# A change to a kernel

A Trainium2 kernel in raw Bass. Each change is traced through the code before it is run; then its result is given, and at the end why.

## The inputs

From the reference program:

~~~python
D_MODEL = 1024
BATCH = 1
SEQ = 128
DEPTH = 1
DEC_BATCH = 1
DEC_SEQ = 512
PAST_LEN = 128
GRID_W = 64
EPS = 1e-6
HY_CH = 512
HY_SHORT = 3
HY_EMB = 33
HY_FILT_HID = 64
HY_MIN_DECAY = math.log(1e-2) / 1.5
HY_MAX_DECAY = math.log(1e-2) / 0.3
GLA_HEADS = 4
GLA_DK = 64
GLA_DV = 128
GLA_KEY = GLA_HEADS * GLA_DK
GLA_VAL = GLA_HEADS * GLA_DV
GLA_RANK = 16
GLA_GATE_NORM = 16.0
GLA_CHUNK = 64
MIX_W = HY_CH + GLA_VAL
IN_COLS = 3 * HY_CH + 2 * GLA_KEY + 2 * GLA_VAL + 2 * GLA_RANK
PEER_HEADS = 8
PEER_NKEYS = 128
PEER_EXPERTS = PEER_NKEYS * PEER_NKEYS
PEER_DQ = 256
PEER_TOPK = 16
PEER_BLOCK = 128
kernel_name = "hyena_gla_peer_diffusion_step"
~~~

The reference program's inputs, by name, type and shape:

~~~text
x_prompt: float32 [1, 128, 1024]
x_sample: float32 [1, 512, 1024]
state_gla: float32 [1, 1, 2, 4, 64, 128]
c: float32 [1, 1024]
c_ctx: float32 [1024]
w_ada: float32 [1, 1024, 6144]
b_ada: float32 [1, 6144]
norm_pre1: float32 [1, 1024]
norm_post1: float32 [1, 1024]
norm_pre2: float32 [1, 1024]
norm_post2: float32 [1, 1024]
w_in: float32 [1, 1024, 3104]
hy_conv_w: float32 [1, 3, 1536]
hy_conv_b: float32 [1, 1536]
hf_w1: float32 [1, 33, 64]
hf_b1: float32 [1, 64]
hf_w2: float32 [1, 64, 64]
hf_b2: float32 [1, 64]
hf_w3: float32 [1, 64, 1024]
hf_freq: float32 [1, 64]
hy_bias: float32 [1, 512]
gla_w2_f: float32 [1, 16, 256]
gla_b_f: float32 [1, 256]
gla_w2_b: float32 [1, 16, 256]
gla_b_b: float32 [1, 256]
gla_norm: float32 [1, 128]
w_out: float32 [1, 1024, 1024]
peer_wq: float32 [1, 1024, 2048]
peer_keys: float32 [1, 8, 2, 128, 128]
peer_u: float32 [1, 16384, 1024]
peer_v: float32 [1, 16384, 1024]
~~~

## The kernel

This version passes the check below. Parts that the changes do not touch are left out, as marked.

~~~python
import math
from contextlib import ExitStack
import numpy as np
import concourse.bass as bass
from concourse import mybir
ALU = mybir.AluOpType
ACT = mybir.ActivationFunctionType
AX_X = mybir.AxisListType.X
F32 = mybir.dt.float32
F32R = mybir.dt.float32r
U32 = mybir.dt.uint32
P = 128
D = 1024
KD = D // P
LP, LS = 128, 512
T = LP + LS
NT = T // P
HY = 512
CT = HY // P
SHORT = 3
ROW = 64
EMB, HID = 33, 64
DK, DV, HEADS = 64, 128, 4
RANK = 16
GATE_NORM = 16.0
EPS = 1e-6
W_V, W_OG, W_QK, W_LR = 2048, 2560, 1536, 3072
PH, NKEYS, TOPK = 8, 128, 16
HP = 2 * PH
HK = PH * TOPK
NBLK = 128
KiB = 1024
NEG = -3.0e38
C_BADA = 0
# ... lines 35 to 38 left out
C_CW = C_POST2 + KD
C_CB = C_CW + SHORT * 3 * CT
C_HB = C_CB + 3 * CT
C_GB = C_HB + CT
C_ALL = C_GB + 4
NADA, NHYB = 12, 6
BLK_A = 48
TOK_BLK = 8
GRP = 4
KV_ORDER = [(0, "f"), (0, "b"), (1, "f"), (4, "b"), (2, "f"), (3, "b"), (3, "f"), (2, "b")]
def seq_of(tile):
    return 0 if tile == 0 else 1
def bass_hybrid_layer(nc, x, cvec, w_ada, w_in, w_out, w_q, cols, hfcols, hf_w1, hf_w2, hf_w3,
                      gla_w2, gnorm, state, keys_t, u_t, v_tab, zfeat, decay, tab_fwd, tab_inv, tab_p,
                      masks, ident_d, iota_d, out, out_state):
    a_dram = nc.dram_tensor("gelu_scratch", [NBLK, P, T], F32, kind="Internal").ap()
    g_dram = nc.dram_tensor("gate_scratch", [NBLK, P, T], F32, kind="Internal").ap()
    ctx = ExitStack()
    with ctx:
        base = 17 * KiB
        def at(name, kib, shape, dt=F32):
            return nc.alloc_sbuf_tensor_at(name, shape, dt, offset=int(base + kib * KiB))
        def sem(name):
            return ctx.enter_context(nc.semaphore(name))
# ... lines 63 to 76 left out
        zt = at("zt", 148, [P, NT, 512])
# ... lines 78 to 112 left out
        uhi = at("uhi", 96, [P, 2, KD, 128], F32R)
        ulo = at("ulo", 104, [P, 2, KD, 128], F32R)
        aout = at("aout", 112, [P, 4, T])
        eB = at("eB", 128, [P, 4, 128], F32R)
        eAh = at("eAh", 130, [P, 4, 128], F32R)
        eAl = at("eAl", 132, [P, 4, 128], F32R)
        gst = at("gst", 139, [P, 2, 128, 64])
        yacc = at("yacc", 28, [P, NT, D])
        whi = at("whi", 48, [P, 2, GRP, T], F32R)
# ... lines 122 to 129 left out
        def small(name, shape, dt=F32):
            n = int(np.prod(shape[1:])) * 4
            t = nc.alloc_sbuf_tensor_at(name, shape, dt, offset=base + place[0])
            place[0] += (n + 31) // 32 * 32
            return t
        ident = small("ident", [P, 128])
# ... lines 136 to 141 left out
        cs = small("cs", [P, KD, 2])
        cin = small("cin", [P, KD, 2])
        stat = small("stat", [P, 4, 24])
        er = small("er", [P, 4, NT])
        assert base + place[0] <= 229344, place
        w_lr = at("w_lr", 198, [P, KD, 2 * RANK])
        tabp = at("tabp", 199, [P, 4, 128])
        hbend = at("hbend", 201, [P, 4, NT])
        mask = at("mask", 201.25, [P, 2, 128])
        hfc = at("hfc", 202.25, [HID, 3])
        fw1 = at("fw1", 197, [EMB, HID])
        fw2 = at("fw2", 197.5, [HID, HID])
        zf = at("zf", 60, [EMB, T])
        ft = at("ft", 64, [HID, 2, T])
        gw2 = at("gw2", 183, [RANK, 512])
        gnrow = at("gnrow", 202.5, [P, 128])
        ones_m = at("ones_m", 36, [P, 128])
        st_out = at("st_out", 36.5, [P, 2, 2, 128])
        sval = at("sval", 28 + 10.5, [P, HP, 16])
        sidx = at("sidx", 128 - 1, [P, HP, 16], U32)
        selw = at("selw", 188, [P, NT, 3, HK])
        work = at("work", 198, [P, 6, HK])
        itopf = at("itopf", 201, [P, HP, 16])
        ps = ctx.enter_context(nc.psum_tensor("ps", [P, 8, 512], F32))
        psf = ps[:, :, :].rearrange("p b n -> p (b n)")
        order = ["fa_p", "fa_s", "fb_p", "fb_s"]
        order += [f"fc{t}{d}" for t in range(NT) for d in "fb"]
        order += [f"ada{i}" for i in range(4)]
        order += ["tr1_p0", "tr1_p1"] + [f"tr1_{k}" for k in range(KD)]
        order += [f"hy{c}{s}" for c in range(3 * CT) for s in "ps"]
        order += [f"kd{f}{d}" for f in range(NT) for d in "cs"]
        order += [f"v{t}" for t in range(NT)] + [f"og{t}" for t in range(NT)]
        order += [f"zt{t}" for t in range(NT)]
        order += [f"zd{f}{d}" for f in range(NT) for d in "cs"]
        order += [f"yi{c}{s}" for c in range(CT) for s in "ps"]
        order += [f"lr{d}{s}" for d in "fb" for s in "ps"]
        order += [f"qk{c}{s}" for c in range(4) for s in "ps"]
        order += [f"la{j}{s}" for j in range(4) for s in "ps"]
        order += [f"kT{c}" for c in range(NT)]
        order += [f"kv{c}{d}" for c, d in KV_ORDER]
        for c in range(NT):
            order += [f"at{c}0", f"at{c}1"] + ([f"o{c - 1}"] if c else [])
        order += [f"o{NT - 1}"]
        order += [f"ada{i}" for i in range(4, NADA)]
        order += [f"gr{g}{s}{h}" for g in range(2) for s in range(2) for h in range(2)]
        order += [f"ot{c}" for c in range(NT)]
        order += [f"mx{h}{t}" for h in range(2) for t in range(NT)]
# ... lines 189 to 196 left out
        bank_full = sem("bank_full")
        drained = [sem(f"drained{b}") for b in range(8)]
        def bank(u, a=0, b=512):
            return ps[:, unit[u] % 8, a:b]
        def wait_bank_free(eng, u):
            if unit[u] >= 8:
                eng.wait_ge(drained[unit[u] % 8], unit[u] // 8)
        def wait_unit(eng, u):
            eng.wait_ge(bank_full, unit[u] + 1)
        def drain_of(u):
            return drained[unit[u] % 8]
        def wait_drained(eng, u):
            eng.wait_ge(drained[unit[u] % 8], unit[u] // 8 + 1)
        ld_small = sem("ld_small")
# ... lines 211 to 220 left out
        w_landed = [sem(f"w_landed{i}") for i in range(3)]
        const_ready = sem("const_ready")
        cs_ready = sem("cs_ready")
        f_arg = sem("f_arg")
        f_sin = sem("f_sin")
        kpm_ready = sem("kpm_ready")
        ssq1 = sem("ssq1")
# ... lines 228 to 265 left out
        loads = []
# ... lines 267 to 271 left out
        def last_unit(l):
            kind, i = l
            if kind == "ada":
                return f"ada{i}"
            if kind == "out":
                return f"mx{i // 512}{NT - 1}"
            if kind == "q":
                return f"q{i // P + 3}s"
            return {0: "hy3s", 512: "hy7s", 1024: "hy11s", W_V: f"v{NT - 1}", W_OG: f"og{NT - 1}", W_QK: "qk3s"}[i]
        def wtile(l):
            return wring[:, wslot[l] % 3]
        def wait_w(eng, l):
            eng.wait_ge(w_landed[wslot[l] % 3], 16 * (wslot[l] // 3 + 1))
        scols = slice(LP, T)
        def seq_cols(s):
            return (0, LP) if s == "p" else (LP, T)
# ... lines 288 to 293 left out
        gelu_done = sem("gelu_done")
# ... lines 295 to 301 left out
        onehot_used = sem("onehot_used")
# ... lines 303 to 321 left out
        NU = len(order)
        NB_BODY_A, NB_BODY_B = 4, 2 * 64 // TOK_BLK
        IT_A, IT_B = BLK_A // NB_BODY_A, (NBLK - BLK_A) // NB_BODY_B
        assert IT_B * 2 * 64 == T
        IT_2 = NBLK // (2 * GRP)
        def loop(eng, n, body, *more):
            body(0, True, *more)
            with eng.Fori(1, n) as it:
                body(it, False, *more)
        block = ctx.enter_context(nc.Block())
        @block.sync
        def _(sp_):
            def small_load(dst, src, s):
                sp_.dma_start(dst, src).then_inc(s, 16)
# ... lines 336 to 343 left out
            def load_w(l):
                kind, i = l
                n = wslot[l]
                if n >= 3:
                    wait_unit(sp_, last_unit(loads[n - 3]))
                src, c0 = {"ada": (w_ada, 512 * i), "in": (w_in, i), "out": (w_out, i), "q": (w_q, i)}[kind]
                sp_.dma_start(wtile(l), src.rearrange("(k p) n -> p k n", p=P)[:, :, c0:c0 + 512]
                              ).then_inc(w_landed[n % 3], 16)
            load_w(loads[0])
            small_load(x_sb[:], x.rearrange("(t p) d -> p t d", p=P), ld_x)
            load_w(loads[1])
            load_w(loads[2])
            small_load(dec_sb[:], decay, ld_dec)
            small_load(tab[:], tab_fwd, ld_tab)
            small_load(tabp[:], tab_p, ld_tab)
            small_load(w_lr[:], w_in.rearrange("(k p) n -> p k n", p=P)[:, :, W_LR:W_LR + 2 * RANK], ld_lr)
            small_load(mask[:], masks, ld_lr)
            small_load(gnrow[:], gnorm.rearrange("(o e) -> o e", o=1).broadcast_to([P, DV]), ld_lr)
            small_load(iota[:], iota_d, ld_lr)
            for l in loads[3:12]:
                load_w(l)
            wait_unit(sp_, f"zd{NT - 1}s")
            small_load(tab[:], tab_inv, ld_tabi)
            sp_.wait_ge(y_ready, NT)
            small_load(gw2[:], gla_w2, ld_gw)
            small_load(s_cur[:], state, ld_state)
            for l in loads[12:18]:
                load_w(l)
            sp_.wait_ge(o_ready, NT)
            small_load(x_sb[:], x.rearrange("(t p) d -> p t d", p=P), ld_xr)
            small_load(keysT[:], keys_t, ld_keys)
            sp_.wait_ge(st_out_ready, 2)
            small_load(out_state.rearrange("o r (k h) d e -> (o h d) r k e", h=2), st_out[:], stored)
            for l in loads[18:]:
                load_w(l)
            def load_u(n, slot):
                sp_.dma_start(uraw[:, slot], u_t[bass.ds(n, 1)].rearrange("o p k e -> p (o k) e")
                              ).then_inc(u_landed[slot], 16)
            def store_a(n, slot):
                sp_.wait_ge(gelu_done, n + 1)
                sp_.dma_start(a_dram[bass.ds(n, 1)].rearrange("o p t -> p (o t)"), aout[:, slot]
                              ).then_inc(a_stored[slot], 16)
# ... lines 386 to 388 left out
            def step_a(it, first, b0, nb, last):
                for b in range(nb):
                    n = it * nb + b + b0
                    store_a(n, b % 4)
                    if not last:
                        sp_.wait_ge(uhi_ready, n + 1)
                        sp_.wait_ge(ulo_ready, n + 1)
                        load_u(n + 4, b % 4)
            loop(sp_, IT_A, lambda it, first: step_a(it, first, 0, NB_BODY_A, False))
            def step_b(it):
                for b in range(NB_BODY_B):
                    n = it * NB_BODY_B + b + BLK_A
                    store_a(n, b % 4)
                    sp_.wait_ge(uhi_ready, n + 1)
                    sp_.wait_ge(ulo_ready, n + 1)
                    if not (isinstance(it, int) and n + 4 >= NBLK):
                        load_u(n + 4, b % 4)
                    if b % 8 == 7:
                        half = b // 8
                        sp_.wait_ge(gate_staged, it * 32 + 16 * (half + 1))
                        sp_.dma_start(g_dram.rearrange("i p (c t) -> c p i t", t=64)[
                            bass.ds(it * 2 + half, 1)].rearrange("o p i t -> (o p) i t"), gst[:, half]
                            ).then_inc(g_stored[half], 16)
# ... lines 412 to 441 left out
        def _(pe):
            def rows(t):
                return slice(t * P, (t + 1) * P)
            def transposes(u, pieces):
                wait_bank_free(pe, u)
                for j, a in enumerate(pieces):
                    last = pe.transpose(bank(u, j * P, (j + 1) * P), a, ident[:])
                last.then_inc(bank_full, 1)
            def both(up, us, m, pieces, wait=None):
                wait_bank_free(pe, up)
                wait_bank_free(pe, us)
                n = len(pieces)
                for j, (w, ap, as_) in enumerate(pieces):
                    p_ = pe.matmul(bank(up, 0, LP)[0:m], w, ap, start=(j == 0), stop=(j == n - 1))
                    s_ = pe.matmul(bank(us)[0:m], w, as_, start=(j == 0), stop=(j == n - 1))
                    if j == n - 1:
                        p_.then_inc(bank_full, 1)
                s_.then_inc(bank_full, 1)
# ... lines 460 to 464 left out
            for t in range(NT):
                for j, d in enumerate("fb"):
                    u = f"fc{t}{d}"
                    wait_bank_free(pe, u)
                    pe.matmul(bank(u), fh[:, 1, rows(t)], fw3[:, j * HY:(j + 1) * HY], start=True, stop=True
                              ).then_inc(bank_full, 1)
            def ada(i):
                u = f"ada{i}"
                wait_w(pe, ("ada", i))
                wait_bank_free(pe, u)
                for c in range(4):
                    for k in range(KD):
                        last = pe.matmul(bank(u, 2 * c, 2 * c + 2), wtile(("ada", i))[:, k, c * P:(c + 1) * P],
                                         cs[:, k, :], start=(k == 0), stop=(k == KD - 1))
                last.then_inc(bank_full, 1)
            pe.wait_ge(cs_ready, 1)
            for i in range(4):
                ada(i)
            pe.wait_ge(ld_small, 16 * 3)
            pe.wait_ge(xn_ready, NT)
            for h in range(2):
# ... lines 486 to 498 left out
            def spectrum(name, a_c, a_s):
                for f in range(NT):
                    for j, (d, a) in enumerate((("c", a_c), ("s", a_s))):
                        u = f"{name}{f}{d}"
                        wait_bank_free(pe, u)
                        if f == 0:
                            last = pe.matmul(bank(u), tabp[:, j], a(0), start=True, stop=True)
                        else:
                            for t in range(4):
                                last = pe.matmul(bank(u), tab[:, t, j, (f - 1) * P:f * P], a(1 + t),
                                                 start=(t == 0), stop=(t == 3))
                        last.then_inc(bank_full, 1)
            spectrum("kd", lambda t: kp[:, t], lambda t: km[:, t])
            for name, l in (("v", ("in", W_V)), ("og", ("in", W_OG))):
                wait_w(pe, l)
                for t in range(NT):
                    u = f"{name}{t}"
                    wait_bank_free(pe, u)
                    for k in range(KD):
                        last = pe.matmul(bank(u), hT[:, k, rows(t)], wtile(l)[:, k, :], start=(k == 0), stop=(k == KD - 1))
                    last.then_inc(bank_full, 1)
            pe.wait_ge(z_ready, CT)
            for t in range(NT):
                transposes(f"zt{t}", [z[:, c, rows(t)] for c in range(CT)])
            for t in range(NT):
                wait_drained(pe, f"zt{t}")
            spectrum("zd", lambda t: zt[:, t], lambda t: zt[:, t])
            pe.wait_ge(y_ready, NT)
            pe.wait_ge(ld_tabi, 16)
            for c in range(CT):
                cc = slice(c * P, (c + 1) * P)
                up, us = f"yi{c}p", f"yi{c}s"
                wait_bank_free(pe, up)
                pe.matmul(bank(up, 0, LP), Yc[:, 0, cc], tabp[:, 2], start=True, stop=False)
                pe.matmul(bank(up, 0, LP), Yn[:, 0, cc], tabp[:, 3], start=False, stop=True).then_inc(bank_full, 1)
                wait_bank_free(pe, us)
                for f in range(4):
# ... lines 536 to 548 left out
                wait_drained(pe, u)
            for j in range(4):
                both(f"la{j}p", f"la{j}s", P, [(gw2[:, j * P:(j + 1) * P], lr_sb[:, j // 2, 0:LP], lr_sb[:, j // 2, LP:T])])
            pe.wait_ge(qe_ready, 1)
            for c in range(NT):
                transposes(f"kT{c}", [ek[:, j, rows(c)] for j in range(4)])
            for c in range(NT):
# ... lines 556 to 565 left out
            def chunk_out(c):
                u = f"o{c}"
                pe.wait_ge(am_ready, c + 1)
                if c == 0:
                    pe.wait_ge(sp_ready, 1)
                wait_bank_free(pe, u)
                for kt in range(2):
                    pair = bank(u, 256 * kt, 256 * kt + 256)
                    if c:
                        for j in range(2):
                            pe.matmul(pair, eq[:, 2 * j + kt, rows(c)], spd[:, j, c - 1, kt].rearrange("p x e -> p (x e)"),
                                      start=(j == 0), stop=False, skip_group_check=True)
                    for h in (2 * kt, 2 * kt + 1):
                        hc = slice(h * P, (h + 1) * P)
                        last = pe.matmul(bank(u, h * P, (h + 1) * P), am[:, c % 2, 0, hc], v_sb[:, c, hc],
                                         start=(c == 0), stop=True, skip_group_check=True)
                last.then_inc(bank_full, 1)
            for c in range(NT):
                for x in range(2):
# ... lines 585 to 587 left out
                    for q in range(4):
                        last = pe.matmul(bank(u, q * P, (q + 1) * P), ek[r, q, rows(c)], eq[r, q, rows(c)],
                                         start=True, stop=True)
                    last.then_inc(bank_full, 1)
                if c:
                    chunk_out(c - 1)
            chunk_out(NT - 1)
            for i in range(4, NADA):
                ada(i)
            n = 0
            for g in range(2):
                for s in range(2):
# ... lines 600 to 627 left out
            def key_scores(h):
                wait_drained(pe, f"q{h}p")
                wait_drained(pe, f"q{h}s")
                wait_bank_free(pe, f"sc{h}p")
                pe.matmul(bank(f"sc{h}p", 0, NKEYS), qbuf[:, h % 2, 0:LP], keysT[:, h, :], start=True, stop=True
                          ).then_inc(bank_full, 1)
                wait_bank_free(pe, f"sc{h}s")
                for t in range(1, NT):
                    last = pe.matmul(bank(f"sc{h}s", (t - 1) * NKEYS, t * NKEYS), qbuf[:, h % 2, rows(t)],
                                     keysT[:, h, :], start=True, stop=True)
                last.then_inc(bank_full, 1)
# ... lines 639 to 651 left out
            def first_products(n, b, first):
                pe.wait_ge(uhi_ready, n + 1)
                pe.wait_ge(ulo_ready, n + 1)
                if not (first and b < 2):
                    pe.wait_ge(gelu_done, n - 1)
                hb = 1024 * (b % 2)
                for k in range(KD):
                    parts = ((uhi, h2hi), (uhi, h2lo), (ulo, h2hi))
                    for j, (w, h) in enumerate(parts):
                        st, en = k == 0 and j == 0, k == KD - 1 and j == 2
                        pe.matmul(psf[:, hb:hb + 512], w[:, b % 2, k, :], h[:, k, 0:512], start=st, stop=en)
                        last = pe.matmul(psf[:, hb + 512:hb + T], w[:, b % 2, k, :], h[:, k, 512:T], start=st, stop=en)
                last.then_inc(h_full, 1)
            def step_a(it, first):
                for b in range(NB_BODY_A):
                    first_products(it * NB_BODY_A + b, b, first)
# ... lines 668 to 675 left out
            def step_b(it, first):
                for b in range(NB_BODY_B):
                    first_products(it * NB_BODY_B + b + BLK_A, b, False)
                    for q in range(TOK_BLK):
                        tok = it * NB_BODY_B * TOK_BLK + b * TOK_BLK + q
                        quad = b * 2 + q // 4
                        if q % 4 == 0 and not (first and quad < 2):
                            pe.wait_ge(gate_staged, it * 32 + quad - 1)
                        pe.wait_ge(onehot_ready, tok + 1)
                        o_ = ps[:, 4 + quad % 2, (q % 4) * P:(q % 4 + 1) * P]
                        pe.matmul(o_, eB[:, q % 4], eAh[:, q % 4], start=True, stop=False)
                        pe.matmul(o_, eB[:, q % 4], eAl[:, q % 4], start=False, stop=True).then_inc(onehot_used, 1)
            loop(pe, IT_B, step_b)
            pe.wait_ge(gelu_done, NBLK)
            pe.wait_ge(gate_staged, T // 4)
            def step_2(it, first):
# ... lines 692 to 707 left out
        PI = 3.1415925
        MAGIC = 12582912.0
        @block.vector
        def _(dve):
            chain = [0]
            def seq(ins):
                chain[0] += 1
                ins.then_inc(seq_dve, 1)
                dve.wait_ge(seq_dve, chain[0])
            def rsqrt_mean(row, n, width, ms, rt, parts=1):
                v = stat[:, row, 0:n]
                if parts == 2:
                    seq(dve.tensor_tensor(v, v, stat[:, row, n:2 * n], ALU.add))
                dve.tensor_scalar(v, v, 1.0 / width, EPS, ALU.mult, ALU.add).then_inc(ms, 1)
                dve.wait_ge(rt, 1)
                seq(dve.reciprocal(v, v))
# ... lines 724 to 753 left out
            for t in range(NT):
                dve.tensor_scalar(x_sb[:, t], x_sb[:, t], stat[:, 0, t:t + 1], None, ALU.mult).then_inc(xn_ready, 1)
            def modulation(i):
                u = f"ada{i}"
                wait_unit(dve, u)
                seq_pair = bank(u, 0, 8).rearrange("p (c s) -> p c s", s=2)
                dve.tensor_tensor(mod[:, 4 * i:4 * i + 4, :], seq_pair,
                                  colv[:, C_BADA + 4 * i:C_BADA + 4 * i + 4].unsqueeze(2).broadcast_to([P, 4, 2]),
                                  ALU.add).then_inc(drain_of(u), 1)
                wait_drained(dve, u)
            dve.wait_ge(ld_small, 16 * 3)
            for i in range(4):
                modulation(i)
            def modulated(dst, c, g):
                seq(dve.scalar_tensor_tensor(dst[:], mod[:, c:c + KD, :], 1.0,
                                             colv[:, g:g + KD].unsqueeze(2).broadcast_to([P, KD, 2]), ALU.add, ALU.mult))
# ... lines 770 to 832 left out
            for j in range(4):
                for s in "ps":
# ... lines 835 to 839 left out
                    dve.tensor_scalar(la[:, j, c0:c1], bank(u, 0, c1 - c0), b, 0.0, ALU.add, ALU.min
                                      ).then_inc(drain_of(u), 1)
            for s in "ps":
                wait_drained(dve, f"la3{s}")
            dve.scalar_tensor_tensor(eq[:], la[:], -2.0, eq[:], ALU.mult, ALU.add).then_inc(ax_ready, 1)
            dve.wait_ge(ln_done, 1)
            seq(dve.tensor_tensor(la[:], la[:], eq[:], ALU.subtract))
            ones_b = ones_m[:, 0:P]
            for j in range(4):
                for c in range(NT):
                    src, dst = la[:, j, c * P:(c + 1) * P], bc[:, j, c * P:(c + 1) * P]
# ... lines 851 to 855 left out
            seq(dve.tensor_scalar(hbend[:, 0:2], bc4[:, 0:2, :, P - 1], 0.5, None, ALU.mult))
            dve.tensor_scalar(hbend[:, 2:4], bc4[:, 2:4, :, 0], 0.5, None, ALU.mult).then_inc(hb_ready, 1)
            dve.wait_ge(hb_ready, 1)
            for j in range(4):
                last = dve.tensor_tensor(bc4[:, j], bc4[:, j], hbend[:, j].unsqueeze(2).broadcast_to([P, NT, P]), ALU.subtract)
            last.then_inc(bc_ready, 1)
            dve.wait_ge(exp_done, 1)
            for c in range(4):
                for s in "ps":
                    wait_drained(dve, f"qk{c}{s}")
            for j in range(2):
                dve.tensor_tensor(ek[:, 2 * j:2 * j + 2], ek[:, 2 * j:2 * j + 2], qk[:, 2:4], ALU.mult)
            for j in range(2):
                last = dve.tensor_tensor(eq[:, 2 * j:2 * j + 2], eq[:, 2 * j:2 * j + 2], qk[:, 0:2], ALU.mult)
            last.then_inc(qe_ready, 1)
            dve.wait_ge(ld_state, 16)
            def er_of(r, j, c):
                return er[r, 2 * j:2 * j + 2, c].unsqueeze(2).broadcast_to([r.stop - r.start, 2, P])
            dve.wait_ge(spd_zero, 1)
            def before_chunk(j, c):
                for h in range(2):
                    r = slice(64 * h, 64 * h + 64)
                    last = dve.tensor_tensor(spd[r, j, c - 1, :, h], s_cur[r, j], er_of(r, j, c), ALU.mult)
                return last
# ... lines 880 to 922 left out
                seq(dve.tensor_tensor(o_sb[:, c].rearrange("p (h e) -> p h e", e=DV), o_sb[:, c].rearrange("p (h e) -> p h e", e=DV),
                                      stat[:, 1, 4 * c:4 * c + 4].unsqueeze(2).broadcast_to([P, HEADS, DV]), ALU.mult))
                dve.tensor_tensor(o_sb[:, c], o_sb[:, c], og_sb[:, c], ALU.mult).then_inc(o_ready, 1)
            for i in range(4, NADA):
                modulation(i)
            modulated(scale2, 4 * KD, C_PRE2)
            for g, (c, w) in enumerate(((2 * KD, C_POST1), (5 * KD, C_POST2))):
                seq(dve.tensor_tensor(gcol[:, g], mod[:, c:c + KD, :],
# ... lines 931 to 1038 left out
            def step_b(it, first):
                for q in range(NB_BODY_B * TOK_BLK):
                    tok = it * NB_BODY_B * TOK_BLK + q
                    if not (first and q < 4):
                        dve.wait_ge(onehot_used, tok - 3)
                    s = q % 4
                    col = bass.ds(tok, 1)
                    dve.tensor_scalar(eB[:, s], iota[:], cols_hk[:, 1, col], None, ALU.is_equal)
                    dve.tensor_scalar(eAh[:, s], iota[:], cols_hk[:, 0, col], cols_hk[:, 2, col], ALU.is_equal, ALU.mult)
                    dve.tensor_scalar(eAl[:, s], iota[:], cols_hk[:, 0, col], cols_hk[:, 3, col], ALU.is_equal, ALU.mult
                                      ).then_inc(onehot_ready, 1)
# ... lines 1050 to 1054 left out
            def split_weights(it, b, first):
                n = it * 2 * GRP + b
                s = b % 4
                dve.wait_ge(a_landed[s], it * 32 + 16 * (b // 4 + 1))
                dve.wait_ge(g_landed[s], it * 32 + 16 * (b // 4 + 1))
                dve.tensor_tensor(ain[:, s], ain[:, s], gin[:, s], ALU.mult).then_inc(w_ready, 1)
                dve.wait_ge(whi_ready, n + 1)
                dve.tensor_tensor(wlo[:, b // GRP, b % GRP], ain[:, s], whi[:, b // GRP, b % GRP].bitcast(F32),
                                  ALU.subtract).then_inc(wlo_ready, 1)
            def add_up(it, g):
                for u in range(2 * NT):
                    t, h = u // 2, u % 2
                    uu = g * 2 * NT + u
                    dve.wait_ge(y_full, it * 4 * NT + uu + 1)
                    y_ = yacc[:, t, h * 512:(h + 1) * 512]
                    dve.tensor_tensor(y_, ps[:, uu % 5, :], y_, ALU.add).then_inc(y_added, 1)
            for b in range(GRP):
                split_weights(0, b, True)
            def step_2(it, first, last):
                for b in range(GRP, 2 * GRP):
                    split_weights(it, b, first)
                add_up(it, 0)
                if not last:
                    for b in range(GRP):
                        split_weights(it + 1, b, False)
                add_up(it, 1)
# ... lines 1081 to 1091 left out
        def _(act):
            chain = [0]
            def seq(ins):
                chain[0] += 1
                ins.then_inc(seq_act, 1)
                act.wait_ge(seq_act, chain[0])
            act.wait_ge(ld_small, 16 * 3)
            act.activation(cs[:], cin[:], ACT.Silu).then_inc(cs_ready, 1)
            for layer in range(2):
                act.wait_ge(f_arg, layer + 1)
# ... lines 1102 to 1107 left out
                               accum_out=stat[:, 0, t:t + 1]).then_inc(ssq1, 1)
            act.wait_ge(ms1, 1)
            act.activation(stat[:, 0, 0:NT], stat[:, 0, 0:NT], ACT.Sqrt).then_inc(rt1, 1)
            for c in range(3 * CT):
                dst = (x0, x1, z)[c // CT]
                for s in "ps":
                    u = f"hy{c}{s}"
                    c0, c1 = seq_cols(s)
                    wait_unit(act, u)
                    act.activation(dst[:, c % CT, c0:c1], bank(u, 0, c1 - c0), ACT.Identity,
                                   bias=colv[:, C_CB + c:C_CB + c + 1],
                                   scale=colv[:, C_CW + 3 * CT + c:C_CW + 3 * CT + c + 1]).then_inc(hyc1, 1)
            def move(u, dst, src=None, func=ACT.Copy, **kw):
                wait_unit(act, u)
                act.activation(dst, bank(u) if src is None else src, func, **kw).then_inc(drain_of(u), 1)
            for f in range(NT):
                for j, d in enumerate("cs"):
                    move(f"kd{f}{d}", Kcs[:, f, j])
            for t in range(NT):
                move(f"v{t}", v_sb[:, t])
            for t in range(NT):
                move(f"og{t}", og_sb[:, t], func=ACT.Silu)
            for t in range(NT):
                move(f"zt{t}", zt[:, t])
            act.wait_ge(y_ready, NT)
            for j, d in enumerate("fb"):
                for s in "ps":
# ... lines 1135 to 1143 left out
            act.wait_ge(ax_ready, 1)
            seq(act.activation(eq[:], eq[:], ACT.Exp, scale=-1.0))
            act.activation(eq[:], eq[:], ACT.Ln, bias=1.0).then_inc(ln_done, 1)
            act.wait_ge(hb_ready, 1)
            act.activation(er[:], hbend[:], ACT.Exp, scale=1 / GATE_NORM).then_inc(er_ready, 1)
            act.wait_ge(bc_ready, 1)
            act.activation(ek[:], bc[:], ACT.Exp, scale=-1 / GATE_NORM)
            act.activation(eq[:], bc[:], ACT.Exp, scale=1 / GATE_NORM).then_inc(exp_done, 1)
            for c in range(NT):
                move(f"kT{c}", keT[:, c].rearrange("p j n -> p (j n)"))
            for c in range(NT):
                move(f"o{c}", o_sb[:, c])
# ... lines 1156 to 1191 left out
            def split_u(n, b, first):
                act.wait_ge(u_landed[b % 4], n_round(n, b))
                if not (first and b < 2):
                    act.wait_ge(h_full, n - 1)
                    act.wait_ge(ulo_ready, n - 1)
                act.activation(uhi[:, b % 2], uraw[:, b % 4], ACT.Copy).then_inc(uhi_ready, 1)
            def n_round(n, b):
                return (n - b % 4) * 4 + 16
            def gelu(n, b, first):
                act.wait_ge(h_full, n + 1)
                if not first:
                    act.wait_ge(a_stored[b % 4], (n - b % 4) * 4)
                hb = 1024 * (b % 2)
                act.activation(aout[:, b % 4], psf[:, hb:hb + T], ACT.Gelu_apprx_tanh).then_inc(gelu_done, 1)
            split_u(0, 0, True)
            def pair(n, b, first, first_split):
                split_u(n + 1, b + 1, first_split)
                gelu(n, b, first)
            def stage(it, b, first):
                for q in range(2):
                    quad = 2 * b + q
                    act.wait_ge(onehot_used, it * 128 + 4 * (quad + 1))
                    half, off = b // 8, (quad % 16) * 4
                    if quad % 16 == 0 and not first:
                        act.wait_ge(g_stored[half], it * 16)
                    act.activation(gst[:, half, :, off:off + 4], ps[:, 4 + quad % 2, :].rearrange("p (q i) -> p i q", q=4),
                                   ACT.Copy).then_inc(gate_staged, 1)
# ... lines 1219 to 1225 left out
            def step_b(it, first, last):
                for b in range(NB_BODY_B):
                    n = it * NB_BODY_B + b + BLK_A
                    if last and b == NB_BODY_B - 1:
                        gelu(n, b, False)
                    else:
                        pair(n, b, False, False)
                    stage(it, b, first)
# ... lines 1234 to 1238 left out
            def high_parts(it, b, first):
                n = it * 2 * GRP + b
                g, s = b // GRP, b % 4
                if not first:
                    act.wait_ge(y_full, it * 4 * NT - 2 * NT * (2 - g) + 2 * NT)
                act.wait_ge(v_landed[s], it * 32 + 16 * (b // 4 + 1))
                act.activation(vhi[:, g, b % GRP], vraw[:, s], ACT.Copy).then_inc(vhi_ready, 1)
                act.wait_ge(w_ready, n + 1)
                act.activation(whi[:, g, b % GRP], ain[:, s], ACT.Copy).then_inc(whi_ready, 1)
            def step_2(it, first):
                for b in range(2 * GRP):
                    high_parts(it, b, first)
# ... lines 1251 to 1269 left out
            def split_u(n, b, first):
                pool.wait_ge(uhi_ready, n + 1)
                if not (first and b < 2):
                    pool.wait_ge(h_full, n - 1)
                pool.tensor_tensor(ulo[:, b % 2], uraw[:, b % 4], uhi[:, b % 2].bitcast(F32), ALU.subtract).then_inc(ulo_ready, 1)
            def step_u(it, first):
                for b in range(4):
                    split_u(it * 4 + b, b, first)
            loop(pool, NBLK // 4, step_u)
            pool.wait_ge(yacc_clear, 1)
            def step_2(it, first):
                for b in range(2 * GRP):
                    n = it * 2 * GRP + b
                    g = b // GRP
                    pool.wait_ge(vhi_ready, n + 1)
                    pool.tensor_tensor(vlo[:, g, b % GRP], vraw[:, b % 4], vhi[:, g, b % GRP].bitcast(F32), ALU.subtract
                                       ).then_inc(vlo_ready, 1)
            loop(pool, IT_2, step_2)
def shape_constants():
# ... lines 1289 to 1300 left out
    def tables(L):
        ang = np.pi * np.outer(np.arange(L), 2 * np.arange(L) + 1) / (2 * L)
        return np.cos(ang), np.sin(ang)
    C, S = tables(LS)
    fwd = np.stack([C, S], 1).reshape(4, P, 2, LS).transpose(1, 0, 2, 3)
    inv = np.stack([C.T / LS, S.T / LS], 1).reshape(4, P, 2, LS).transpose(1, 0, 2, 3)
    C, S = tables(LP)
# ... lines 1308 to 1313 left out
def kernel(**inputs):
# ... lines 1315 to 1317 left out
    def columns(v):
        return v.reshape(-1, P).T
# ... lines 1320 to 1340 left out
    for name, v in data.items():
        arrays[f"in_{name}"] = np.ascontiguousarray(v)
        args.append(nc.dram_tensor(f"in_{name}", v.shape, F32, kind="ExternalInput").ap())
    outs = [("out_x", [T, D]), ("out_state", [1, 1, 2, HEADS, DK, DV])]
    for name, shape in outs:
        args.append(nc.dram_tensor(name, shape, F32, kind="ExternalOutput").ap())
# ... lines 1347 to 1350 left out
def build(nc, args):
    args[-1] = args[-1].rearrange("b l q h d e -> (b l) q h d e")
    bass_hybrid_layer(nc, *args)
~~~

## The check

Each version is built for the chip and then run in the instruction-level simulator with its race detector on. The run must end, and the outputs must be finite and agree with the reference within bounds. A version can fail by a data race, a semaphore race, a deadlock, NaN or inf, wrong values, a read of memory that it has not written, or a refusal by the build. The simulator fills memory that was never written with NaN and refuses most reads of bytes that still belong to an earlier tile. The race detector takes semaphore waits and drains, with what follows from them, as order. Queue order serves between TensorE's matmuls and transposes, except in the row-tile case below; on another engine it does not order a compute instruction's write after an earlier compute instruction's read, whatever the distance. It also counts as data races, when nothing orders them, two engines on one PSUM bank and 32-partition quadrant, reads included; two matmuls from different row tiles of one tiling mode into one bank and quadrant; and two Pool instructions in which different Q7 cores both read or both write the same 16 partitions, the cores being counted from each operand's start partition. A wait on an engine's compute instruction covers its earlier compute instructions. Most reads of SBUF or PSUM bytes last written under another tensor's name are refused, padding included.

## Change 1, to the kernel above

~~~diff
--- before.py
+++ after.py
@@ -14,6 +14,7 @@
 KD = D // P
 LP, LS = 128, 512
 T = LP + LS
+TH = T // 2
 NT = T // P
 HY = 512
 CT = HY // P
@@ -44,6 +45,7 @@
 NADA, NHYB = 12, 6
 BLK_A = 48
 TOK_BLK = 8
+RING = 8
 GRP = 4
 KV_ORDER = [(0, "f"), (0, "b"), (1, "f"), (4, "b"), (2, "f"), (3, "b"), (3, "f"), (2, "b")]
 def seq_of(tile):
@@ -113,9 +115,9 @@
         uhi = at("uhi", 96, [P, 2, KD, 128], F32R)
         ulo = at("ulo", 104, [P, 2, KD, 128], F32R)
         aout = at("aout", 112, [P, 4, T])
-        eB = at("eB", 128, [P, 4, 128], F32R)
-        eAh = at("eAh", 130, [P, 4, 128], F32R)
-        eAl = at("eAl", 132, [P, 4, 128], F32R)
+        eB = at("eB", 122, [P, RING, 128], F32R)
+        eAh = at("eAh", 126, [P, RING, 128], F32R)
+        eAl = at("eAl", 130, [P, RING, 128], F32R)
         gst = at("gst", 139, [P, 2, 128, 64])
         yacc = at("yacc", 28, [P, NT, D])
         whi = at("whi", 48, [P, 2, GRP, T], F32R)
@@ -143,6 +145,7 @@
         cin = small("cin", [P, KD, 2])
         stat = small("stat", [P, 4, 24])
         er = small("er", [P, 4, NT])
+        ones_m = small("ones_m", [P, 128])
         assert base + place[0] <= 229344, place
         w_lr = at("w_lr", 198, [P, KD, 2 * RANK])
         tabp = at("tabp", 199, [P, 4, 128])
@@ -151,38 +154,42 @@
         hfc = at("hfc", 202.25, [HID, 3])
         fw1 = at("fw1", 197, [EMB, HID])
         fw2 = at("fw2", 197.5, [HID, HID])
+        modrow = at("modrow", 36, [2, 2, 512])
         zf = at("zf", 60, [EMB, T])
         ft = at("ft", 64, [HID, 2, T])
         gw2 = at("gw2", 183, [RANK, 512])
         gnrow = at("gnrow", 202.5, [P, 128])
-        ones_m = at("ones_m", 36, [P, 128])
-        st_out = at("st_out", 36.5, [P, 2, 2, 128])
+        st_out = at("st_out", 36, [P, 2, 2, 128])
         sval = at("sval", 28 + 10.5, [P, HP, 16])
         sidx = at("sidx", 128 - 1, [P, HP, 16], U32)
         selw = at("selw", 188, [P, NT, 3, HK])
         work = at("work", 198, [P, 6, HK])
         itopf = at("itopf", 201, [P, HP, 16])
         ps = ctx.enter_context(nc.psum_tensor("ps", [P, 8, 512], F32))
-        psf = ps[:, :, :].rearrange("p b n -> p (b n)")
         order = ["fa_p", "fa_s", "fb_p", "fb_s"]
         order += [f"fc{t}{d}" for t in range(NT) for d in "fb"]
-        order += [f"ada{i}" for i in range(4)]
+        for i in range(4):
+            order += [f"ada{i}"] + ([f"adc{i - 1}"] if i else [])
+        order += ["adc3"]
         order += ["tr1_p0", "tr1_p1"] + [f"tr1_{k}" for k in range(KD)]
         order += [f"hy{c}{s}" for c in range(3 * CT) for s in "ps"]
         order += [f"kd{f}{d}" for f in range(NT) for d in "cs"]
-        order += [f"v{t}" for t in range(NT)] + [f"og{t}" for t in range(NT)]
+        order += [f"v{t}" for t in range(NT)]
         order += [f"zt{t}" for t in range(NT)]
         order += [f"zd{f}{d}" for f in range(NT) for d in "cs"]
+        order += [f"og{t}" for t in range(NT)]
         order += [f"yi{c}{s}" for c in range(CT) for s in "ps"]
         order += [f"lr{d}{s}" for d in "fb" for s in "ps"]
         order += [f"qk{c}{s}" for c in range(4) for s in "ps"]
         order += [f"la{j}{s}" for j in range(4) for s in "ps"]
+        for i in range(4, NADA):
+            order += [f"ada{i}"] + ([f"adc{i - 1}"] if i > 4 else [])
+        order += [f"adc{NADA - 1}"]
         order += [f"kT{c}" for c in range(NT)]
         order += [f"kv{c}{d}" for c, d in KV_ORDER]
         for c in range(NT):
             order += [f"at{c}0", f"at{c}1"] + ([f"o{c - 1}"] if c else [])
         order += [f"o{NT - 1}"]
-        order += [f"ada{i}" for i in range(4, NADA)]
         order += [f"gr{g}{s}{h}" for g in range(2) for s in range(2) for h in range(2)]
         order += [f"ot{c}" for c in range(NT)]
         order += [f"mx{h}{t}" for h in range(2) for t in range(NT)]
@@ -221,6 +228,7 @@
         w_landed = [sem(f"w_landed{i}") for i in range(3)]
         const_ready = sem("const_ready")
         cs_ready = sem("cs_ready")
+        modrow_ready = sem("modrow_ready")
         f_arg = sem("f_arg")
         f_sin = sem("f_sin")
         kpm_ready = sem("kpm_ready")
@@ -351,30 +359,30 @@
                               ).then_inc(w_landed[n % 3], 16)
             load_w(loads[0])
             small_load(x_sb[:], x.rearrange("(t p) d -> p t d", p=P), ld_x)
-            load_w(loads[1])
-            load_w(loads[2])
             small_load(dec_sb[:], decay, ld_dec)
+            for l in loads[1:5]:
+                load_w(l)
             small_load(tab[:], tab_fwd, ld_tab)
             small_load(tabp[:], tab_p, ld_tab)
             small_load(w_lr[:], w_in.rearrange("(k p) n -> p k n", p=P)[:, :, W_LR:W_LR + 2 * RANK], ld_lr)
             small_load(mask[:], masks, ld_lr)
             small_load(gnrow[:], gnorm.rearrange("(o e) -> o e", o=1).broadcast_to([P, DV]), ld_lr)
             small_load(iota[:], iota_d, ld_lr)
-            for l in loads[3:12]:
+            for l in loads[5:11]:
                 load_w(l)
             wait_unit(sp_, f"zd{NT - 1}s")
             small_load(tab[:], tab_inv, ld_tabi)
             sp_.wait_ge(y_ready, NT)
             small_load(gw2[:], gla_w2, ld_gw)
             small_load(s_cur[:], state, ld_state)
-            for l in loads[12:18]:
+            for l in loads[11:21]:
                 load_w(l)
             sp_.wait_ge(o_ready, NT)
             small_load(x_sb[:], x.rearrange("(t p) d -> p t d", p=P), ld_xr)
             small_load(keysT[:], keys_t, ld_keys)
             sp_.wait_ge(st_out_ready, 2)
             small_load(out_state.rearrange("o r (k h) d e -> (o h d) r k e", h=2), st_out[:], stored)
-            for l in loads[18:]:
+            for l in loads[21:]:
                 load_w(l)
             def load_u(n, slot):
                 sp_.dma_start(uraw[:, slot], u_t[bass.ds(n, 1)].rearrange("o p k e -> p (o k) e")
@@ -472,14 +480,25 @@
                 u = f"ada{i}"
                 wait_w(pe, ("ada", i))
                 wait_bank_free(pe, u)
+                for k in range(KD):
+                    last = pe.matmul(bank(u)[0:2], cs[:, k, :], wtile(("ada", i))[:, k, :], start=(k == 0), stop=(k == KD - 1))
+                last.then_inc(bank_full, 1)
+            def ada_cols(i):
+                u = f"adc{i}"
+                pe.wait_ge(modrow_ready, i + 1)
+                wait_bank_free(pe, u)
                 for c in range(4):
-                    for k in range(KD):
-                        last = pe.matmul(bank(u, 2 * c, 2 * c + 2), wtile(("ada", i))[:, k, c * P:(c + 1) * P],
-                                         cs[:, k, :], start=(k == 0), stop=(k == KD - 1))
+                    last = pe.transpose(bank(u, 2 * c, 2 * c + 2), modrow[:, i % 2, c * P:(c + 1) * P], ident[0:2, 0:2])
                 last.then_inc(bank_full, 1)
+            def modulations(i0, i1):
+                for i in range(i0, i1):
+                    ada(i)
+                    if i > i0:
+                        ada_cols(i - 1)
+                ada_cols(i1 - 1)
             pe.wait_ge(cs_ready, 1)
-            for i in range(4):
-                ada(i)
+            pe.wait_ge(ld_small, 16 * 3)
+            modulations(0, 4)
             pe.wait_ge(ld_small, 16 * 3)
             pe.wait_ge(xn_ready, NT)
             for h in range(2):
@@ -509,7 +528,7 @@
                                                  start=(t == 0), stop=(t == 3))
                         last.then_inc(bank_full, 1)
             spectrum("kd", lambda t: kp[:, t], lambda t: km[:, t])
-            for name, l in (("v", ("in", W_V)), ("og", ("in", W_OG))):
+            def by_token(name, l):
                 wait_w(pe, l)
                 for t in range(NT):
                     u = f"{name}{t}"
@@ -517,12 +536,14 @@
                     for k in range(KD):
                         last = pe.matmul(bank(u), hT[:, k, rows(t)], wtile(l)[:, k, :], start=(k == 0), stop=(k == KD - 1))
                     last.then_inc(bank_full, 1)
+            by_token("v", ("in", W_V))
             pe.wait_ge(z_ready, CT)
             for t in range(NT):
                 transposes(f"zt{t}", [z[:, c, rows(t)] for c in range(CT)])
             for t in range(NT):
                 wait_drained(pe, f"zt{t}")
             spectrum("zd", lambda t: zt[:, t], lambda t: zt[:, t])
+            by_token("og", ("in", W_OG))
             pe.wait_ge(y_ready, NT)
             pe.wait_ge(ld_tabi, 16)
             for c in range(CT):
@@ -549,6 +570,7 @@
                 wait_drained(pe, u)
             for j in range(4):
                 both(f"la{j}p", f"la{j}s", P, [(gw2[:, j * P:(j + 1) * P], lr_sb[:, j // 2, 0:LP], lr_sb[:, j // 2, LP:T])])
+            modulations(4, NADA)
             pe.wait_ge(qe_ready, 1)
             for c in range(NT):
                 transposes(f"kT{c}", [ek[:, j, rows(c)] for j in range(4)])
@@ -592,8 +614,6 @@
                 if c:
                     chunk_out(c - 1)
             chunk_out(NT - 1)
-            for i in range(4, NADA):
-                ada(i)
             n = 0
             for g in range(2):
                 for s in range(2):
@@ -654,13 +674,13 @@
                 pe.wait_ge(ulo_ready, n + 1)
                 if not (first and b < 2):
                     pe.wait_ge(gelu_done, n - 1)
-                hb = 1024 * (b % 2)
+                hb = 2 * (b % 2)
                 for k in range(KD):
                     parts = ((uhi, h2hi), (uhi, h2lo), (ulo, h2hi))
                     for j, (w, h) in enumerate(parts):
                         st, en = k == 0 and j == 0, k == KD - 1 and j == 2
-                        pe.matmul(psf[:, hb:hb + 512], w[:, b % 2, k, :], h[:, k, 0:512], start=st, stop=en)
-                        last = pe.matmul(psf[:, hb + 512:hb + T], w[:, b % 2, k, :], h[:, k, 512:T], start=st, stop=en)
+                        for a in range(2):
+                            last = pe.matmul(ps[:, hb + a, 0:TH], w[:, b % 2, k, :], h[:, k, a * TH:(a + 1) * TH], start=st, stop=en)
                 last.then_inc(h_full, 1)
             def step_a(it, first):
                 for b in range(NB_BODY_A):
@@ -683,8 +703,8 @@
                             pe.wait_ge(gate_staged, it * 32 + quad - 1)
                         pe.wait_ge(onehot_ready, tok + 1)
                         o_ = ps[:, 4 + quad % 2, (q % 4) * P:(q % 4 + 1) * P]
-                        pe.matmul(o_, eB[:, q % 4], eAh[:, q % 4], start=True, stop=False)
-                        pe.matmul(o_, eB[:, q % 4], eAl[:, q % 4], start=False, stop=True).then_inc(onehot_used, 1)
+                        pe.matmul(o_, eB[:, q], eAh[:, q], start=True, stop=False)
+                        pe.matmul(o_, eB[:, q], eAl[:, q], start=False, stop=True).then_inc(onehot_used, 1)
             loop(pe, IT_B, step_b)
             pe.wait_ge(gelu_done, NBLK)
             pe.wait_ge(gate_staged, T // 4)
@@ -754,7 +774,7 @@
             for t in range(NT):
                 dve.tensor_scalar(x_sb[:, t], x_sb[:, t], stat[:, 0, t:t + 1], None, ALU.mult).then_inc(xn_ready, 1)
             def modulation(i):
-                u = f"ada{i}"
+                u = f"adc{i}"
                 wait_unit(dve, u)
                 seq_pair = bank(u, 0, 8).rearrange("p (c s) -> p c s", s=2)
                 dve.tensor_tensor(mod[:, 4 * i:4 * i + 4, :], seq_pair,
@@ -844,6 +864,8 @@
             dve.scalar_tensor_tensor(eq[:], la[:], -2.0, eq[:], ALU.mult, ALU.add).then_inc(ax_ready, 1)
             dve.wait_ge(ln_done, 1)
             seq(dve.tensor_tensor(la[:], la[:], eq[:], ALU.subtract))
+            for i in range(4, 5):
+                modulation(i)
             ones_b = ones_m[:, 0:P]
             for j in range(4):
                 for c in range(NT):
@@ -859,6 +881,7 @@
             for j in range(4):
                 last = dve.tensor_tensor(bc4[:, j], bc4[:, j], hbend[:, j].unsqueeze(2).broadcast_to([P, NT, P]), ALU.subtract)
             last.then_inc(bc_ready, 1)
+            modulation(5)
             dve.wait_ge(exp_done, 1)
             for c in range(4):
                 for s in "ps":
@@ -868,6 +891,8 @@
             for j in range(2):
                 last = dve.tensor_tensor(eq[:, 2 * j:2 * j + 2], eq[:, 2 * j:2 * j + 2], qk[:, 0:2], ALU.mult)
             last.then_inc(qe_ready, 1)
+            for i in range(6, NADA):
+                modulation(i)
             dve.wait_ge(ld_state, 16)
             def er_of(r, j, c):
                 return er[r, 2 * j:2 * j + 2, c].unsqueeze(2).broadcast_to([r.stop - r.start, 2, P])
@@ -923,8 +948,6 @@
                 seq(dve.tensor_tensor(o_sb[:, c].rearrange("p (h e) -> p h e", e=DV), o_sb[:, c].rearrange("p (h e) -> p h e", e=DV),
                                       stat[:, 1, 4 * c:4 * c + 4].unsqueeze(2).broadcast_to([P, HEADS, DV]), ALU.mult))
                 dve.tensor_tensor(o_sb[:, c], o_sb[:, c], og_sb[:, c], ALU.mult).then_inc(o_ready, 1)
-            for i in range(4, NADA):
-                modulation(i)
             modulated(scale2, 4 * KD, C_PRE2)
             for g, (c, w) in enumerate(((2 * KD, C_POST1), (5 * KD, C_POST2))):
                 seq(dve.tensor_tensor(gcol[:, g], mod[:, c:c + KD, :],
@@ -1039,9 +1062,9 @@
             def step_b(it, first):
                 for q in range(NB_BODY_B * TOK_BLK):
                     tok = it * NB_BODY_B * TOK_BLK + q
-                    if not (first and q < 4):
-                        dve.wait_ge(onehot_used, tok - 3)
-                    s = q % 4
+                    if not (first and q < RING):
+                        dve.wait_ge(onehot_used, tok + 1 - RING)
+                    s = q % RING
                     col = bass.ds(tok, 1)
                     dve.tensor_scalar(eB[:, s], iota[:], cols_hk[:, 1, col], None, ALU.is_equal)
                     dve.tensor_scalar(eAh[:, s], iota[:], cols_hk[:, 0, col], cols_hk[:, 2, col], ALU.is_equal, ALU.mult)
@@ -1095,6 +1118,15 @@
                 chain[0] += 1
                 ins.then_inc(seq_act, 1)
                 act.wait_ge(seq_act, chain[0])
+            def move(u, dst, src=None, func=ACT.Copy, **kw):
+                wait_unit(act, u)
+                act.activation(dst, bank(u) if src is None else src, func, **kw).then_inc(drain_of(u), 1)
+            def mod_row(i):
+                if i >= 2:
+                    wait_unit(act, f"adc{i - 2}")
+                move(f"ada{i}", modrow[:, i % 2], bank(f"ada{i}")[0:2])
+                wait_drained(act, f"ada{i}")
+                act.sem_inc(modrow_ready, 1)
             act.wait_ge(ld_small, 16 * 3)
             act.activation(cs[:], cin[:], ACT.Silu).then_inc(cs_ready, 1)
             for layer in range(2):
@@ -1108,6 +1140,8 @@
                                accum_out=stat[:, 0, t:t + 1]).then_inc(ssq1, 1)
             act.wait_ge(ms1, 1)
             act.activation(stat[:, 0, 0:NT], stat[:, 0, 0:NT], ACT.Sqrt).then_inc(rt1, 1)
+            for i in range(4):
+                mod_row(i)
             for c in range(3 * CT):
                 dst = (x0, x1, z)[c // CT]
                 for s in "ps":
@@ -1117,18 +1151,15 @@
                     act.activation(dst[:, c % CT, c0:c1], bank(u, 0, c1 - c0), ACT.Identity,
                                    bias=colv[:, C_CB + c:C_CB + c + 1],
                                    scale=colv[:, C_CW + 3 * CT + c:C_CW + 3 * CT + c + 1]).then_inc(hyc1, 1)
-            def move(u, dst, src=None, func=ACT.Copy, **kw):
-                wait_unit(act, u)
-                act.activation(dst, bank(u) if src is None else src, func, **kw).then_inc(drain_of(u), 1)
             for f in range(NT):
                 for j, d in enumerate("cs"):
                     move(f"kd{f}{d}", Kcs[:, f, j])
             for t in range(NT):
                 move(f"v{t}", v_sb[:, t])
             for t in range(NT):
+                move(f"zt{t}", zt[:, t])
+            for t in range(NT):
                 move(f"og{t}", og_sb[:, t], func=ACT.Silu)
-            for t in range(NT):
-                move(f"zt{t}", zt[:, t])
             act.wait_ge(y_ready, NT)
             for j, d in enumerate("fb"):
                 for s in "ps":
@@ -1144,11 +1175,15 @@
             act.wait_ge(ax_ready, 1)
             seq(act.activation(eq[:], eq[:], ACT.Exp, scale=-1.0))
             act.activation(eq[:], eq[:], ACT.Ln, bias=1.0).then_inc(ln_done, 1)
+            for i in range(4, 7):
+                mod_row(i)
             act.wait_ge(hb_ready, 1)
             act.activation(er[:], hbend[:], ACT.Exp, scale=1 / GATE_NORM).then_inc(er_ready, 1)
             act.wait_ge(bc_ready, 1)
             act.activation(ek[:], bc[:], ACT.Exp, scale=-1 / GATE_NORM)
             act.activation(eq[:], bc[:], ACT.Exp, scale=1 / GATE_NORM).then_inc(exp_done, 1)
+            for i in range(7, NADA):
+                mod_row(i)
             for c in range(NT):
                 move(f"kT{c}", keT[:, c].rearrange("p j n -> p (j n)"))
             for c in range(NT):
@@ -1201,8 +1236,9 @@
                 act.wait_ge(h_full, n + 1)
                 if not first:
                     act.wait_ge(a_stored[b % 4], (n - b % 4) * 4)
-                hb = 1024 * (b % 2)
-                act.activation(aout[:, b % 4], psf[:, hb:hb + T], ACT.Gelu_apprx_tanh).then_inc(gelu_done, 1)
+                hb = 2 * (b % 2)
+                act.activation(aout[:, b % 4].rearrange("p (a t) -> p a t", a=2), ps[:, hb:hb + 2, 0:TH],
+                               ACT.Gelu_apprx_tanh).then_inc(gelu_done, 1)
             split_u(0, 0, True)
             def pair(n, b, first, first_split):
                 split_u(n + 1, b + 1, first_split)
~~~

### Trace

1. Hunks in order.
   - Constants `TH` = 320 and `RING` = 8.
   - `eB`, `eAh`, `eAl` become eight slots at 122, 126 and 130 KiB.
   - `ones_m` goes to the small area, `modrow` [2, 2, 512] is new at 36 KiB, and `st_out` is at 36 KiB. `psf` is removed.
   - `order` gains `adc` units. `og` moves behind `zd`, and `ada4..11` move between `la` and `kT`.
   - Semaphore `modrow_ready` is new. The sync load slices are regrouped.
   - TensorE: `ada` becomes a [2, 512] product, followed by `ada_cols` transposes. `by_token("og")` is later. First products use two 320-column pieces. One-hot operands are indexed by `q`.
   - VectorE: `modulation` reads `adc`. Calls 4..11 are earlier, and the ring wait changes.
   - ScalarE: `move` is hoisted, `mod_row` is added, `zt` goes before `og`, and `gelu` reads two banks.

2. Is the new modulation arithmetic the same? `matmul(bank(u)[0:2], cs[:, k, :], wtile[:, k, :])` gives rows s = 0, 1 and 512 columns, exactly one fp32 bank, the limit the Trainium skill's PSUM page states. ScalarE copies [2, 512] to `modrow[:, i % 2]`. The transpose of `modrow[:, i % 2, c*P:(c+1)*P]`, [2, 128], by `ident[0:2, 0:2]` gives [128, 2] in columns 2c and 2c+1. `bank(u, 0, 8).rearrange("p (c s) -> p c s", s=2)` expects that layout. Nothing accumulates across the four transposes, so a cleared written-bit does no harm. TensorE waits `ld_small` before using `ident`.

3. Is `modrow` synchronised? `mod_row(i)` waits for `ada{i}`, copies, then `wait_drained` holds ScalarE's sequencer until the copy has completed. Only then does `sem_inc(modrow_ready, 1)` fire, so the increment is no mere dispatch signal. `ada_cols(i)` waits `modrow_ready >= i + 1`: 1 for i=0, 5 for i=4, 12 for i=11. Reuse of a slot is closed by `wait_unit(act, f"adc{i - 2}")`; row 4 waits for adc2, row 11 for adc9.

4. First group of units: `fa..fc` are units 0..13, so ada0 is 14 (bank 6), ada1 15 (bank 7), adc0 16 (bank 0), ada2 17, adc1 18, ada3 19, adc2 20, adc3 21 (bank 5). TensorE issues ada0, ada1, adc0, ada2, adc1, ada3, adc2, adc3, matching `order`. ScalarE reaches `mod_row(0)` after `rt1`, which depends on x and VectorE, not on adc0. VectorE's `modulation(0)` follows the `xn` scaling, so no cycle shows. `tr1_p0` is unit 22, bank 6, and waits drained >= 2, which ada0's copy supplies. The `fc` draining lines are partly left out.

5. Second group: does it deadlock? The eight `la` units precede ada4, so units ada4, ada5, adc4, ada6, adc5, ada7, adc6, ada8 take the banks of la0p..la3s, all drained before `ax_ready`. ScalarE does rows 4, 5, 6 after `ln_done`; row 6 needs adc4, which needs count 5. VectorE's `modulation(4)` needs adc4, then the scan gives `hb_ready` and `bc_ready`, and `modulation(5)` needs adc5 (count 6, already given). ScalarE gives `exp_done` before rows 7..11. adc7 takes ada4's bank (row 4), ada9 ada5's (row 5), adc8 adc4's (`modulation(4)`), ada10 ada6's, adc9 adc5's (`modulation(5)`, ahead of the `exp_done` wait), ada11 ada7's. adc10 takes adc6's bank, drained by `modulation(6)` after `qe_ready`; that needs only `exp_done` and the `qk` drains. adc11 takes ada8's. TensorE waits `qe_ready` only after all these, and VectorE gives it without needing adc10. The chain runs through.

6. Do weight loads arrive? The `loads` list is left out. From the old slices and the use order it reads as ada0..3, three conv blocks, V, OG, QK, ada4..11, out, q; the old use order and the new one agree. `loads[3]` waits for ada0 and `loads[4]` for ada1, neither needing `tab`. Load 10 (ada4) waits for v4. Load 11 (ada5), after `y_ready`, waits for og4; 12 waits for qk3s; 13 for ada4; 17 for ada8; 20 for ada11. All of these precede `o_ready`, and load 21 waits for `mx04`, the last unit of out's first block, behind it. The ring of three is kept by the `ada` product units, which are the readers of `wtile`.

7. `og` behind `zd`: TensorE order is v, zt, zd, og, yi, as in `order`. ScalarE takes v, zt, og in that order. `hT` is still read later by `qk` and `lr`, so the later read of it is not past its life. The `og` products need `zd` banks drained by VectorE, whose `y_ready` does not visibly wait on `og`. No reversed dependence appears.

8. The one-hot ring: bytes are 4 KiB each, 122-126, 126-130, 130-134; `aout` is 112-122 (10 KiB), so they abut. Token tok uses slot tok % 8; TensorE's q in 0..7 is tok % 8 because b*8 and it*128 are multiples of 8. At tok 8 the wait is `onehot_used >= 1`, covering token 0. At tok 64 it is 57, covering token 56. At it=1, q=0, tok 128 waits for 121, covering token 120. The last, 639, waits for 632. `onehot_ready >= tok + 1` covers all three writes.

9. `eAh` now covers `sidx` at 127-128 KiB. Can its reader still be pending? `cols_hk` is derived from the selections before any one-hot write; the routing lines are partly left out, and step_b comes after the whole of routing. No printed line shows a later read of `sidx`.

10. Products: `ps[:, hb + a, 0:TH]` uses banks 0, 1 or 2, 3, 320 columns each, with `h[:, k, 0:320]` and `[320:640]`. `st` holds on the first matmul of each bank. `gelu` reads `ps[:, hb:hb + 2, 0:TH]` as [P, 2, 320] into `aout` split the same way, so token order is preserved. The wait `gelu_done >= n - 1` still frees the bank pair. Gates stay in banks 4 and 5. Every printed use of `psf` is replaced.

11. Memory at 36 KiB: `modrow` covers 36-40, `st_out` 36-38, `sval` from 38.5. `ones_m` has left, so the scan and rows 4..11 do not collide. `modulation(11)` waits for adc11, the last reader, before VectorE's state work; the `st_out` writer is left out, as are many of the allocations. The small area grows by 512 bytes against its assert; that total cannot be formed from the printed lines.

12. Weighing: no printed line leads to a fault. The riskiest new access is the transpose read of `modrow`, closed by `wait_drained(act, f"ada{i}")` before the increment, and by the `adc{i - 2}` wait for reuse. What is left is unseen placement at 36-40 and 122-128 KiB. The forecast is that the version will pass.

Verdict before the run: it passes the check (chance of passing: 80 in 100).

### Result

The version passed the check.

## Why change 1 passed

A near version deadlocked:

~~~text
DeadlockException: Deadlock detected!
simulate(): machine quiescent with 15 timeline(s) still parked — deadlock:
  Core 0: DVE waits for SP, SP waits for PE, PE waits for ACT, ACT waits for DVE.
  The program has branches, so an instruction said to be still to come may never run.
  Core 0: DVE is stuck at I-6571 (EventSemaphore, just before kernel.py:765): ld_dec (Sem111) is 0 and must be >= 16. SP I-164 (DMACopy, kernel.py:343) would add 16, but comes 2 instructions after I-161, where SP is stuck.
[cut]
~~~

From that version to this one:

~~~diff
--- before.py
+++ after.py
@@ -360,7 +360,7 @@
             load_w(loads[0])
             small_load(x_sb[:], x.rearrange("(t p) d -> p t d", p=P), ld_x)
+            small_load(dec_sb[:], decay, ld_dec)
             for l in loads[1:5]:
                 load_w(l)
-            small_load(dec_sb[:], decay, ld_dec)
             small_load(tab[:], tab_fwd, ld_tab)
             small_load(tabp[:], tab_p, ld_tab)
~~~

The near version breaks the sync queue's opening order. `load_w` carries a wait once `n >= 3`: `wait_unit(sp_, last_unit(loads[n - 3]))`. So `for l in loads[1:5]` holds two waits on TensorE work, those of loads 3 and 4. A load needed for that TensorE work must not stand behind them.

The passing version issues `small_load(dec_sb[:], decay, ld_dec)` before that loop, behind, among the printed lines, only `load_w(loads[0])` and the x load, neither of which waits. The kernel before the change was safe too: among the printed lines only loads 0, 1 and 2 and the x load, none of which waits, preceded it.

The near version puts the line after the loop. Its message gives the ring: DVE is stuck with `ld_dec` at 0, needing 16; SP I-164, which would add it, comes behind I-161, where SP is stuck; SP waits for PE, PE for ACT, ACT for DVE. Moving that one line is the whole printed difference.

Which of the two load waits I-161 is, and which TensorE and ScalarE instructions are parked, is not named; the VectorE wait on `ld_dec` is in left-out lines. The rule comes from the code and message: a queue blocked at a wait issues nothing behind it. No run was made on a chip.

The trace in hindsight. The forecast was right. The deciding step should have been 6, but it closes only part of the risk: it says of loads 3 and 4 "neither needing `tab`", which is true, and never considers `ld_dec`, the load whose place decides the case. Step 4 likewise calls `rt1` dependent on "x and VectorE" without asking what VectorE waits for. The recounted units, bank reuse for ada4 to adc11, load waits and ring waits hold. Step 6 reconstructs the left-out `loads` list; step 7's "drained by VectorE" and step 9's retirement of `sidx` also rest on left-out lines. The result settles, for the simulator, the doubts over placement at 36 to 40 and 122 to 128 KiB and over the small area's assert.

To carry over. When loads are regrouped on one issuing queue, list every wait now standing ahead of each small load, and check that none of those waits needs work that the small load itself feeds.
